# A change to a kernel

A Trainium2 kernel in raw Bass for eight cores. Each change is traced through the code before it is run; then its result is given, and at the end why.

## The inputs

From the reference program:

~~~python
D_MODEL = 1024
BATCH = 8
SEQ = 4096
DEPTH = 1
D_FF = 2816
D_A = D_MODEL
D_B = D_MODEL
GROUP = 128
CONV_A = 31
CONV_B = 3
EPS = 1e-6
SPLITS = (D_A, 2 * D_A, 2 * D_A + D_B, 2 * D_A + 2 * D_B, 2 * D_A + 3 * D_B, 2 * D_A + 3 * D_B + D_MODEL)
D_IN = 2 * D_A + 3 * D_B + 2 * D_MODEL
kernel_name = "macaron_gated_conformer_shortconv_hybrid"
def setup_inputs(seed: int = 0) -> dict:
    key = jax.random.key(seed)
    ks = jax.random.split(key, 24)
    f32 = jnp.float32
    def nrm(k, shape, fan_in):
        return jax.random.normal(k, shape, f32) * (fan_in ** -0.5)
    def gain(k, shape):
        return 1.0 + 0.01 * jax.random.normal(k, shape, f32)
    L = DEPTH
    return {
        "x": jax.random.normal(ks[0], (BATCH, SEQ, D_MODEL), f32),
        "ffn1_norm": gain(ks[1], (L, D_MODEL)),
        "ffn1_w_gate": nrm(ks[2], (L, D_MODEL, D_FF), D_MODEL),
        "ffn1_w_up": nrm(ks[3], (L, D_MODEL, D_FF), D_MODEL),
        "ffn1_w_down": nrm(ks[4], (L, D_FF, D_MODEL), D_FF),
        "mix_norm": gain(ks[5], (L, D_MODEL)),
        "w_in": nrm(ks[6], (L, D_MODEL, D_IN), D_MODEL),
        "a_dw_w": nrm(ks[7], (L, CONV_A, D_A), CONV_A),
        "a_dw_b": 0.01 * jax.random.normal(ks[8], (L, D_A), f32),
        "a_ln_g": gain(ks[9], (L, D_A)),
        "a_ln_b": 0.01 * jax.random.normal(ks[10], (L, D_A), f32),
        "a_w_out": nrm(ks[11], (L, D_A, D_MODEL), D_A),
        "b_conv_w": nrm(ks[12], (L, CONV_B, D_B), CONV_B),
        "b_w_out": nrm(ks[13], (L, D_B, D_MODEL), D_B),
        "w_o": nrm(ks[14], (L, D_MODEL, D_MODEL), D_MODEL),
        "ffn2_norm": gain(ks[15], (L, D_MODEL)),
        "ffn2_w_gate": nrm(ks[16], (L, D_MODEL, D_FF), D_MODEL),
        "ffn2_w_up": nrm(ks[17], (L, D_MODEL, D_FF), D_MODEL),
        "ffn2_w_down": nrm(ks[18], (L, D_FF, D_MODEL), D_FF),
        "final_norm": gain(ks[19], (D_MODEL,)),
    }
~~~

## The kernel

This version passes the check below. Parts that the changes do not touch are left out, as marked.

~~~python
import numpy as np
import concourse.bass as bass
import concourse.mybir as mybir
from contextlib import ExitStack
from concourse.bass_utils import run_bass_kernel_spmd
F32 = mybir.dt.float32
BF16 = mybir.dt.bfloat16
ALU = mybir.AluOpType
AF = mybir.ActivationFunctionType
N_CORES = 8
D = 1024
KC = 8
SEQ = 4096
W = 1024
NB = W // 512
NT = SEQ // W
FF = 2816
FC = FF // 128
DN = 11
CA = 31
CB = 3
HA = CA - 1
HB = CB - 1
EPS = 1e-6
V_FFN1, V_MIX, V_FFN2, V_FINAL = 0, 8, 16, 24
V_ADWB, V_ALNG, V_ALNB, V_ADW = 32, 40, 48, 56
V_BCW = V_ADW + 8 * CA
NV = V_BCW + 8 * CB
RING = 6 // NB
NSLOT = 6
NFP = 5
NSTG = 8
NSQ = 2
NABUF = 2
# ... lines 35 to 40 stand in the diff
RESIDENT = [u for u in UNITS if u[:2] in ((0, 1), (NT - 1, 2))]
HALVED = [u[0] for n, ph in enumerate(PHASES) for u in ph[:1] if u[:2] == (n - 1, 2)]
def span(a):
    if isinstance(a, tuple) and len(a) == 3:
        return a[2] * 512, a[2] * 512 + 512
    return 0, W
def tile(a):
    return a[0] if isinstance(a, tuple) else a
def merged_key(t, e):
    return (t, 0, e) if t in HALVED else t
def parts(t, which):
    return [u for u in UNITS if u[:2] == (t, which)]
# ... lines 53 to 60 left out
    kind, i = pid_key
    if kind in ("gu1", "dn1"):
# ... lines 63 to 84 left out
    for (kind, i), n in PID.items():
        out[n] = np.concatenate(seqs[kind][16 * i:16 * i + 16], axis=1)
    return out
def pack_vecs(inp):
    v = np.zeros((128, NV), np.float32)
    def col(a):
        return np.asarray(a, np.float32).reshape(8, 128).T
# ... lines 92 to 101 left out
    v[:, V_BCW:V_BCW + 8 * CB] = bcw.reshape(CB, 8, 128).transpose(2, 1, 0).reshape(128, 8 * CB)
    return v
MM = 216.0 * NB
SLACK = 400.0
COST_PE = {"f": 16 * MM, "d": 22 * MM, "head": 16 * MM, "tail": 24 * MM, "g": 16 * MM, "m": 16 * MM, "o": 8 * MM,
# ... lines 107 to 113 stand in the diff
    pe = [0.0]
    dve = [0.0]
    taps = []
# ... lines 117 to 122 stand in the diff
    def put(kind, a, b=0):
        order.append((kind, a, b))
# ... lines 125 to 135 stand in the diff
            tap()
    def head():
        if heads and len(taps) <= 12:
            t, j = heads[0]
            if ready["um"] >= t and (t == 0 or ready["ln"] >= 8 * (t - 1) + j):
                heads.pop(0)
                fill(pe[0] + COST_PE["head"])
                put("head", t, j)
                taps.extend((t, j, k) for k in range(1, CA))
    def flush():
        while late and late[0][0] <= 0:
            put(*late.pop(0)[1])
    def main(kind, a, b):
        fill(pe[0] + cost(COST_PE, kind, a))
        put(kind, a, b)
        for x in late:
            x[0] -= 1
        flush()
        head()
        pe[0] = max(pe[0], dve[0] - (RING - 1) * 8 * MM)
    def unit(u, nxt, same, um_for, fin_for, merged):
# ... lines 157 to 163 stand in the diff
                late.append([2, ("os", merged, f + 1)])
                if f == 6:
# ... lines 166 to 171 stand in the diff
                if f == 5:
                    ready["um"] = 0
# ... lines 174 to 188 stand in the diff
                put("um", um_for, d - 1)
        if u == LAST:
            for x in late:
                x[0] = 0
            flush()
# ... lines 194 to 214 stand in the diff
                norm["l2"] = True
            elif norm["la"] == KC:
                put("lp", t, 0)
                put("lp", t, 1)
# ... lines 219 to 244 stand in the diff
        if t not in HALVED:
            for i in range(2):
                put("u", nxt, i)
            main("m", t, KC - 1)
# ... lines 249 to 254 left out
        else:
            main("m", t, KC - 1)
            for e in (0, 1):
                a = merged_key(t, e)
                for i in range(KC):
                    main("o", a, i)
                    late.append([2, ("os", a, i)])
                    if i == KC - 1:
                        late.append([2, ("ro", a, 0)])
# ... lines 264 to 274 stand in the diff
        if p == 0:
            heads.extend((0, j) for j in range(KC))
        for n, u in enumerate(ph):
            same = n + 1 < len(ph)
            nxt = UNITS[UNITS.index(u) + 1] if u != LAST else None
            um_for = p + 1 if not same and p + 1 < NT else None
            unit(u, nxt, same, um_for, fin_for, merged)
            merged = None
            fin_for = u if u[1] == 2 else None
        if p < NT:
            while heads and heads[0][0] == p:
                while len(taps) > 12:
                    tap()
                head()
            if p + 1 < NT:
                heads.extend((p + 1, j) for j in range(KC))
# ... lines 291 to 298 stand in the diff
        U_BUF[_u] = (_p + 1) % 2
class Tables:
    def __init__(self, sem):
        self.num = {}
# ... lines 303 to 306 left out
        num = self.num
        self.group = {}
        self.freed = []
        self.fp = {}
        self.fp_freed = []
        self.sq = {}
        self.stg = {}
        self.stg_list = []
        self.stg_prev = []
        entry, counts, owner = 0, [0] * NSTG, [None] * NSTG
        self.store = {}
# ... lines 318 to 320 left out
        for s in ORDER:
# ... lines 322 to 333 left out
            if fps:
                self.fp[s] = len(self.fp_freed)
                self.fp_freed += [(sem[k], v) for k, v in fps]
            if kind in ("xs", "ds", "os"):
                self.sq[s] = len(self.sq)
            if kind in ("rx", "rd", "ro"):
                self.root[s] = len(self.root) + 1
            if kind in ("xs", "ds", "os") and b == 0 or kind == "lp" and b == 0:
                self.stat[s] = len(self.stat_freed)
                if kind == "lp":
# ... lines 344 to 351 stand in the diff
                if entry % NSTG + wide > NSTG:
                    entry += 1
                e = entry % NSTG
                entry += wide
                counts[e] += 16
                self.stg[s] = (e, wide, counts[e])
                self.stg_list.append(s)
# ... lines 359 to 366 stand in the diff
        at = {}
        self.pos = {}
        for i, s in enumerate(ORDER):
            self.pos[s] = i
        for s in ORDER:
# ... lines 372 to 378 stand in the diff
                keys, own = [("tl", c) for c in range(24 * b // 16, (24 * b + 23) // 16 + 1)], (kind, a)
            elif kind in ("g", "m"):
                keys, own = [("gg" if kind == "g" else "yy", b)], (kind, a)
            elif kind == "o":
                keys, own = [("oo", b // 2)], (kind, a)
# ... lines 384 to 414 left out
        for key, n in self.slab.items():
            first.setdefault(n, self.pos[key[0]])
        for n in self.wb:
            self.back_at.setdefault(first[n], []).append(n)
# ... lines 419 to 427 stand in the diff
            return [("d", u, b) for u in parts(tile(a), 1)]
        if kind in ("u", "d") and a[1] == 2:
            return [("o", merged_key(a[0], e), b) for e in (a[2:] if a[0] in HALVED else (0,))]
        if kind == "fin":
# ... lines 432 to 438 stand in the diff
    nc = bass.Bass("TRN2", target_bir_lowering=False)
    xT = nc.dram_tensor("xT", [NT, KC, 128, W], F32, kind="ExternalInput").ap()
    wpack = nc.dram_tensor("wpack", [NSLAB, 128, SLABW], F32, kind="ExternalInput").ap()
    vecs_d = nc.dram_tensor("vecs", [128, NV], F32, kind="ExternalInput").ap()
    outT = nc.dram_tensor("outT", [NT, KC, 128, W], F32, kind="ExternalOutput").ap()
    wbf = nc.dram_tensor("wbf", [NSLAB, 128, SLABW], BF16).ap()
    hs = nc.dram_tensor("hs", [NT, KC, 128, W], F32).ap()
    with ExitStack() as st:
        def sb(name, shape, dt):
            return st.enter_context(nc.sbuf_tensor(name, shape, dt))
        ub = [sb("ub%d" % i, [128, KC, W], BF16) for i in range(2)]
        reg = sb("reg", [128, 24, W], BF16)
        acc = sb("acc", [128, KC, W], F32)
        abuf = [sb("abuf%d" % i, [128, HA + W], F32) for i in range(NABUF)]
        cxb = [sb("cx%d" % i, [128, HB + W], F32) for i in range(NCX)]
# ... lines 454 to 456 left out
        sq = [sb("sq%d" % i, [128, W], BF16) for i in range(NSQ)]
        fp = [sb("fp%d" % i, [128, W], F32) for i in range(NFP)]
        rsX = sb("rsX", [128, W], F32)
# ... lines 460 to 465 left out
        statp = [st.enter_context(nc.psum_tensor("pst%d" % i, [128, W], F32)) for i in range(2 // NB)]
        S = {k: st.enter_context(nc.semaphore("s_" + k)) for k in SEMS}
        s_load = [st.enter_context(nc.semaphore("s_load%d" % i)) for i in range(NSLOT)]
        s_cast = [st.enter_context(nc.semaphore("s_cast%d" % i)) for i in range(NSLOT)]
        s_stage = [st.enter_context(nc.semaphore("s_stage%d" % i)) for i in range(NSTG)]
# ... lines 471 to 477 stand in the diff
        act = [reg[:, f, :] for f in range(FC)]
        bact = [reg[:, j, :] for j in range(8)]
        aact = [reg[:, 8 + j, :] for j in range(8)]
        mm = [reg[:, 16 + j, :] for j in range(8)]
# ... lines 482 to 491 left out
        def staged(s):
            e, _, count = T.stg[s]
            return s_stage[e], count
        def chunk(s):
            e, wide, _ = T.stg[s]
            return stage[:, e * 512:(e + wide) * 512]
        def wblk(n, c):
# ... lines 499 to 509 stand in the diff
        def rs_for(s):
            kind, a, _ = s
            lo, hi = span(a)
            if kind == "um":
                return rsM[a % 2][:]
            if kind == "fin":
                return rs2[:, lo:hi]
            return (rsX if a[1] == 1 else rs2)[:, lo:hi]
        def root_for(s):
            kind, a, _ = s
            if kind == "um":
# ... lines 521 to 531 stand in the diff
        def roots_before(s):
            found = []
            for half in range(*span(s[1]), 512):
                prev = [o for o in ORDER[:T.pos[s]] if o[0] in ("rx", "rd", "ro") and span(o[1])[0] <= half < span(o[1])[1]
# ... lines 536 to 543 left out
        def tensor_program(pe):
            def block(out, lhs, rhs, first, last, a=None):
                lo, hi = span(a)
# ... lines 547 to 553 left out
            def warm(n):
                for _ in range(n):
                    pe.matmul(ring[RING - 1][:, 0:512], lhsT=ones[:], rhs=act[0][:, 0:512], start=True, stop=True)
            pe.wait_ge(S["ones"], 1)
            pe.wait_ge(S["zero"], 1)
            warm(8)
            for s in ORDER:
# ... lines 561 to 572 stand in the diff
                    else:
                        r = eight(ps(g), n, 0, u, a)
                    r.then_inc(S["gate"], 1)
                    if g + 1 >= RING:
                        pe.wait_ge(*T.freed[g + 1 - RING])
                    eight(ps(g + 1), n, 8, u, a).then_inc(S["up"], 1)
                elif kind == "d":
                    g = T.group[s]
                    pe.wait_ge(*T.freed[g - RING])
                    for f in range(FC):
# ... lines 583 to 588 left out
                        r = block(ps(g), wblk(n, c), act[f], f == 0, f == FC - 1, a)
                    r.then_inc(S["down"], 1)
                elif kind in ("xs", "ds", "os"):
                    if s in T.stat and T.stat[s]:
# ... lines 593 to 599 stand in the diff
                    u = [ub[a % 2][:, k, :] for k in range(KC)]
                    g = T.group[s]
                    pe.wait_ge(*landed(n))
                    if b == 0:
                        pe.wait_ge(S["um"], num["um", a, 7])
                    pe.wait_ge(*T.freed[g - RING])
                    eight(ps(g), n, 8, u).then_inc(S["ag"], 1)
                    pe.wait_ge(*T.freed[g + 1 - RING])
                    eight(ps(g + 1), n, 0, u).then_inc(S["av"], 1)
                elif kind == "tail":
                    u = [ub[a % 2][:, k, :] for k in range(KC)]
                    g = T.group[s]
                    for part, name in enumerate(("bxp", "bcp", "bb")):
                        pe.wait_ge(*T.freed[g + part - RING])
# ... lines 614 to 620 left out
                elif kind == "lp":
                    s0 = ("lp", a, 0)
                    g = T.group[s0]
                    if b == 0:
                        pe.wait_ge(*T.freed[g - RING])
                        pe.wait_ge(*T.stat_freed[T.stat[s] - 1])
                    for j in range(4 * b, 4 * b + 4):
                        pe.wait_ge(S["la"], 2 * num["la", a, j])
# ... lines 629 to 631 left out
                elif kind == "g":
# ... lines 633 to 636 left out
                    pe.wait_ge(*T.freed[g - RING])
                    eight(ps(g), n, 0, u).then_inc(S["ga"], 1)
                    pe.wait_ge(*T.freed[g + 1 - RING])
                    eight(ps(g + 1), n, 8, u).then_inc(S["gb"], 1)
                elif kind == "m":
# ... lines 642 to 644 left out
                    if b == 0:
                        pe.wait_ge(S["aact"], num["ln", a, 7])
                        pe.wait_ge(S["bact"], num["tail", a, 7])
                    pe.wait_ge(*T.freed[g - RING])
                    eight(ps(g), n, 0, aact).then_inc(S["ya"], 1)
                    pe.wait_ge(*T.freed[g + 1 - RING])
                    eight(ps(g + 1), n, 8, bact).then_inc(S["yb"], 1)
                elif kind == "o":
                    n = T.slab[s, ("oo", b // 2)]
                    g = T.group[s]
                    pe.wait_ge(*landed(n))
                    pe.wait_ge(*T.freed[g - RING])
                    for k in range(KC):
                        if b == 0 and (k == 0 or k > 5):
# ... lines 659 to 668 stand in the diff
                if kind in ("xs", "ds", "os"):
# ... lines 670 to 678 stand in the diff
                    elif kind == "ds":
                        d = ("d", a, b)
                        ac.wait_ge(S["h"], num[d])
                        src = acc[:, b, lo:hi] if a in RESIDENT else chunk(d)
                    else:
                        o = ("o", a, b)
                        ac.wait_ge(S["h2"], num[o])
                        src = acc[:, b, lo:hi] if tile(a) == NT - 1 else chunk(o)
# ... lines 687 to 692 stand in the diff
                    for p in roots_before(s):
                        ac.wait_ge(*scaled(p))
                    ac.wait_ge(S["stat"], T.sq[x, a, 7] + 1)
                    ac.activation(out=rs_of(s), in_=statp[0][:, lo:hi], func=AF.Sqrt, bias=EPS, scale=1.0).then_inc(S["root"], 1)
                elif kind == "f":
                    i = T.fp[s]
                    lo, hi = span(a)
                    if i >= NFP:
                        ac.wait_ge(*T.fp_freed[i - NFP])
                    ac.wait_ge(S["gate"], n)
                    ac.activation(out=fp[i % NFP][:, lo:hi], in_=ps(T.group[s])[:, lo:hi], func=AF.Silu).then_inc(S["silu"], 1)
                elif kind == "head":
                    i = T.fp[s]
                    buf = abuf[(n - 1) % NABUF]
                    ac.wait_ge(*T.fp_freed[i - NFP])
                    ac.wait_ge(S["ag"], n)
                    ac.activation(out=fp[i % NFP][:], in_=ps(T.group[s])[:], func=AF.Tanh, scale=0.5).then_inc(S["th"], 1)
                    if n > NABUF:
                        ac.wait_ge(S["tap"], HA * (n - NABUF))
# ... lines 712 to 716 left out
                    ac.activation(out=buf[:, 0:HA], in_=ahist[:, b, :], func=AF.Copy).then_inc(S["hin"], 1)
                    ac.wait_ge(S["glu"], n)
                    ac.wait_ge(S["hin"], n)
                    ac.activation(out=ahist[:, b, :], in_=buf[:, W:W + HA], func=AF.Copy).then_inc(S["hout"], 1)
                    if a == 0:
                        ac.wait_ge(S["half"], 1)
                        ac.wait_ge(S["um"], num["um", 0, 7])
                        ac.wait_ge(*stored(("d", (0, 1), b)))
                    else:
                        ac.wait_ge(S["aact"], num["ln", a - 1, b])
                    ac.activation(out=acc[:, b, :], in_=buf[:, 0:W], func=AF.Identity, scale=col(V_ADW + b * CA),
                                  bias=col(V_ADWB + b)).then_inc(S["tap0"], 1)
                elif kind == "tail":
                    i = T.fp[s]
                    buf = cxb[(n - 1) % NCX]
                    ac.wait_ge(*T.fp_freed[i - NFP])
                    ac.wait_ge(S["bxp"], n)
                    ac.activation(out=fp[i % NFP][:], in_=ps(T.group[s])[:], func=AF.Copy).then_inc(S["bx"], 1)
                    if n > NCX:
                        ac.wait_ge(S["bact"], n - NCX)
                    if a == 0:
                        ac.wait_ge(S["hist"], 2)
                    else:
                        ac.wait_ge(S["cout"], n - KC)
                    ac.activation(out=buf[:, 0:HB], in_=bhist[:, b, :], func=AF.Copy).then_inc(S["cin"], 1)
# ... lines 742 to 747 stand in the diff
                    ac.wait_ge(S["tap"], HA * num["head", a, b])
                    ac.activation(out=aact[b], in_=acc[:, b, :], func=AF.Square).then_inc(S["la"], 1)
                    ac.activation(out=mm[b], in_=acc[:, b, :], func=AF.Copy).then_inc(S["la"], 1)
                elif kind == "l1":
                    ac.wait_ge(S["lp"], 2 * n)
# ... lines 753 to 759 stand in the diff
                elif kind == "g":
                    i = T.fp[s]
                    ac.wait_ge(*T.fp_freed[i - NFP])
                    ac.wait_ge(S["ga"], n)
                    ac.activation(out=fp[i % NFP][:], in_=ps(T.group[s])[:], func=AF.Tanh, scale=0.5).then_inc(S["tha"], 1)
                    ac.wait_ge(*T.fp_freed[i + 1 - NFP])
                    ac.wait_ge(S["gb"], n)
                    ac.activation(out=fp[(i + 1) % NFP][:], in_=ps(T.group[s] + 1)[:], func=AF.Tanh, scale=0.5).then_inc(S["thb"], 1)
        def last_unit(t):
            return PHASES[t][-1]
        def vector_program(ve):
# ... lines 771 to 777 left out
            for s in ORDER:
                kind, a, b = s
                n = num[s]
                if kind == "f":
                    lo, hi = span(a)
# ... lines 783 to 788 left out
                    ve.tensor_tensor(out=act[b][:, lo:hi], in0=fp[T.fp[s] % NFP][:, lo:hi], in1=ps(T.group[s] + 1)[:, lo:hi],
                                     op=ALU.mult).then_inc(S["act"], 1)
                elif kind == "d":
                    lo, hi = span(a)
                    x = acc[:, b, lo:hi] if a in RESIDENT else chunk(s)
# ... lines 794 to 800 stand in the diff
                elif kind in ("rx", "rd", "ro"):
                    ve.wait_ge(S["root"], T.root[s])
                    ve.reciprocal(out=rs_of(s), in_=rs_of(s)).then_inc(S["rstd"], 1)
                elif kind in ("u", "um", "fin"):
                    ve.wait_ge(S["rstd"], T.root[root_for(s)])
                    if kind == "fin":
                        lo, hi = span(a)
                        if a not in RESIDENT:
                            ve.wait_ge(*staged(s))
                        src = acc[:, b, lo:hi] if a in RESIDENT else chunk(s)
                        out, gain = src, V_FINAL
                    elif kind == "um":
                        if b == 0 and a >= 2:
                            ve.wait_ge(S["gb"], num["g", a - 2, 7])
                        if b == 0:
                            ve.wait_ge(S["up"], num["f", um_after(a), FC - 1])
                        if a > 0:
                            ve.wait_ge(*staged(s))
                        out, gain = ub[a % 2][:, b, :], V_MIX
# ... lines 820 to 832 stand in the diff
                        else:
                            ve.wait_ge(*staged(s))
                            src = chunk(s)
                    ve.scalar_tensor_tensor(out=out, in0=src, scalar=col(gain + b), in1=rs_for(s), op0=ALU.mult,
                                            op1=ALU.mult).then_inc(S[kind], 1)
                elif kind == "head":
                    i = T.fp[s]
                    buf = abuf[(n - 1) % NABUF]
# ... lines 841 to 847 left out
                elif kind == "tap":
                    j, k = b
                    h = num["head", a, j]
                    buf = abuf[(h - 1) % NABUF]
                    if k == 1:
                        ve.wait_ge(S["tap0"], h)
                    else:
                        ve.wait_ge(S["tap"], n - 1)
                    ve.scalar_tensor_tensor(out=acc[:, j, :], in0=buf[:, k:k + W], scalar=col(V_ADW + j * CA + k),
                                            in1=acc[:, j, :], op0=ALU.mult, op1=ALU.add).then_inc(S["tap"], 1)
# ... lines 858 to 881 stand in the diff
                    ve.wait_ge(S["mean"], n)
                    ve.tensor_tensor(out=lnr, in0=nmr, in1=nmr, op=ALU.mult).then_inc(S["msq"], 1)
                    ve.wait_ge(S["msq"], n)
                    ve.tensor_tensor(out=lnr, in0=ps(T.group["lp", a, 0])[:], in1=lnr, op=ALU.subtract).then_inc(S["var"], 1)
# ... lines 886 to 892 left out
                elif kind == "ln":
                    ve.wait_ge(S["la"], 2 * num["la", a, b])
                    ve.tensor_tensor(out=acc[:, b, :], in0=acc[:, b, :], in1=lnr, op=ALU.mult).then_inc(S["lmul"], 1)
                    ve.wait_ge(S["lmul"], n)
                    ve.wait_ge(S["nmr"], num["l2", a, 0])
                    ve.tensor_tensor(out=acc[:, b, :], in0=acc[:, b, :], in1=nmr, op=ALU.add).then_inc(S["ladd"], 1)
                elif kind == "m":
# ... lines 900 to 902 left out
                    ve.wait_ge(S["tha"], num["g", a, b])
                    ve.wait_ge(S["ya"], n)
                    ve.scalar_tensor_tensor(out=p[:], in0=p[:], scalar=1.0, in1=ps(g)[:], op0=ALU.add, op1=ALU.mult).then_inc(S["t1"], 1)
                    ve.wait_ge(S["thb"], num["g", a, b])
                    ve.wait_ge(S["yb"], n)
                    ve.scalar_tensor_tensor(out=q[:], in0=q[:], scalar=1.0, in1=ps(g + 1)[:], op0=ALU.add, op1=ALU.mult).then_inc(S["t2"], 1)
                    if b == 0:
                        ve.wait_ge(S["ladd"], num["ln", a, 7])
                    ve.wait_ge(S["t1"], n)
                    ve.wait_ge(S["t2"], n)
                    ve.tensor_tensor(out=mm[b], in0=p[:], in1=q[:], op=ALU.add).then_inc(S["mm"], 1)
                elif kind == "o":
                    ve.wait_ge(*staged(s))
                    ve.wait_ge(S["out"], n)
                    lo, hi = span(a)
                    out = acc[:, b, lo:hi] if tile(a) == NT - 1 else chunk(s)
                    if tile(a) == NT - 1:
                        ve.wait_ge(S["aact"], num["ln", tile(a), b])
# ... lines 921 to 926 stand in the diff
                t = p[0] - 1
                return (S["yb"], num["m", t, 7]) if f == 0 else (S["out"], num["o", merged_key(t, 1), 7])
            if i == 0 or f > 0 or UNITS[i - 1][:2] == u[:2]:
# ... lines 930 to 941 left out
        def gpsimd_program(po):
            for i, s in enumerate(ORDER):
                kind, a, b = s
                for n in T.load_at.get(i, []):
                    if T.casts[n]:
                        if n >= NSLOT:
# ... lines 948 to 975 stand in the diff
                    sp.wait_ge(*landed(n))
                    if w >= NWB:
                        sp.wait_ge(s_back[w % NWB], 16 * (w // NWB))
                    sp.dma_start(out=wbf[PID[T.slabs[n]]], in_=slots[n % NSLOT][:]).then_inc(s_back[w % NWB], 16)
                for n in T.load_at.get(i, []):
                    if not T.casts[n]:
                        key = T.slabs[n]
                        sp.wait_ge(*T.released[n - NSLOT][:2])
                        if n - NSLOT in T.wb:
                            sp.wait_ge(*written(T.slabs[n - NSLOT]))
                        sp.wait_ge(*written(key))
                        sp.dma_start(out=slots[n % NSLOT][:], in_=wbf[PID[key]]).then_inc(s_load[n % NSLOT], 16)
                for m in T.stage_at.get(i, []):
                    t = T.stg_list[m]
                    kind, a, b = t
                    for o in T.stg_prev[m]:
                        if o[0] == "xs":
                            sp.wait_ge(S["sq"], T.sq[o] + 1)
                        elif o[0] in ("u", "um"):
                            sp.wait_ge(S[o[0]], num[o])
                        elif o in T.store:
                            sp.wait_ge(*stored(o))
                            if o[0] == "d":
                                sp.wait_ge(S["sq"], T.sq["ds", o[1], o[2]] + 1)
                            elif o[0] == "o":
                                sp.wait_ge(S["sq"], T.sq["os", o[1], o[2]] + 1)
                        else:
                            sp.wait_ge(S["h2"], num[o])
                    for o in T.sources(t):
                        sp.wait_ge(*stored(o))
                    lo, hi = span(a)
# ... lines 1007 to 1011 left out
                if s[:2] == ("fin", LAST):
                    lo, hi = span(LAST)
# ... lines 1014 to 1040 left out
~~~

## The check

Each version is built for the chip and then run in the instruction-level simulator with its race detector on. The run must end, and the outputs must be finite and agree with the reference within bounds. A version can fail by a data race, a semaphore race, a deadlock, NaN or inf, wrong values, a read of memory that it has not written, or a refusal by the build. The simulator fills memory that was never written with NaN and refuses most reads of bytes that still belong to an earlier tile. The race detector takes semaphore waits and drains, with what follows from them, as order. Queue order serves between TensorE's matmuls and transposes, except in the row-tile case below; on another engine it does not order a compute instruction's write after an earlier compute instruction's read, whatever the distance. It also counts as data races, when nothing orders them, two engines on one PSUM bank and 32-partition quadrant, reads included; two matmuls from different row tiles of one tiling mode into one bank and quadrant; and two Pool instructions in which different Q7 cores both read or both write the same 16 partitions, the cores being counted from each operand's start partition. A wait on an engine's compute instruction covers its earlier compute instructions. Most reads of SBUF or PSUM bytes last written under another tensor's name are refused, padding included.

## Change 1, to the kernel above

~~~diff
--- before.py
+++ after.py
@@ -35,6 +35,8 @@
 NCX = 1
 NST = 8
 NWB = 6
+NHEAD = 4
+LANDS = 8000.0
 PHASES = [[(1, 1), (2, 1)], [(3, 1, 0), (0, 2)], [(3, 1, 1), (1, 2)], [(2, 2, 0), (2, 2, 1)], [(3, 2, 0), (3, 2, 1)]]
 UNITS = [(0, 1)] + [u for ph in PHASES for u in ph]
 LAST = UNITS[-1]
@@ -107,7 +109,7 @@
            "xs": MM, "ds": MM, "os": MM, "lp": 8 * MM}
 _TT = (W + 145) / 0.96
 _ST = (W + 207) / 0.96
-COST_DVE = {"f": _TT, "d": _TT, "u": _ST, "um": _ST, "fin": _ST, "head": _TT, "tail": 2 * _TT + 2 * _ST + (W / 2 + 150) / 0.96,
+COST_DVE = {"f": _TT, "d": _TT, "u": _ST, "um": _ST, "fin": _ST, "head": _TT, "tail": _TT, "tb": 2 * _ST + _TT,
             "l1": 3 * _TT, "l2": W * 6.4 + _TT, "ln": 2 * _TT, "m": 3 * _TT, "o": _TT, "rx": W * 6.4, "rd": W * 6.4, "ro": W * 6.4}
 def plan():
     order = []
@@ -117,6 +119,7 @@
     heads = []
     late = []
     ready = {"um": -1, "ln": -1}
+    clock = []
     def cost(table, kind, a):
         c = table.get(kind, 0.0)
         return c / 2 + (80.0 if table is COST_DVE else 0.0) if c and span(a) != (0, W) else c
@@ -125,11 +128,17 @@
         pe[0] += cost(COST_PE, kind, a)
         if kind in COST_DVE:
             at = pe[0] if kind in COST_PE else 0.0
+            if kind == "tail":
+                at -= 8 * MM
             dve[0] = max(dve[0], at) + cost(COST_DVE, kind, a)
+        if kind == "sw":
+            ready["ln"] = 8 * a + b
+        clock.append((pe[0], dve[0]))
     def tap():
         t, j, k = taps.pop(0)
         order.append(("tap", t, (j, k)))
         dve[0] += _ST
+        clock.append((pe[0], dve[0]))
     def fill(until):
         dve[0] = max(dve[0], pe[0])
         while taps and dve[0] + _ST <= until + SLACK:
@@ -157,7 +166,7 @@
         first_xs = 3 if merged is None else 11
         every = 2 if merged is None else 1
         other = nxt is not None and nxt[:2] == u[:2] and same
-        for f in range(FC):
+        for f in range(NHEAD if u == (0, 1) else 0, FC):
             main("f", u, f)
             if merged is not None and f < 7:
                 main("o", merged, f + 1)
@@ -166,6 +175,7 @@
                     late.append([2, ("ro", merged, 0)])
             if fin_for is not None and 1 <= f < 9:
                 put("fin", fin_for, f - 1)
+                late.append([2, ("fs", fin_for, f - 1)])
             if u == (1, 1) and 2 <= f < 6:
                 put("um", 0, 2 * f - 4)
                 put("um", 0, 2 * f - 3)
@@ -174,15 +184,17 @@
             if other and 6 <= f < 14:
                 put("u", nxt, f - 6)
             if nxt is not None and nxt[1] == 1 and nxt[2:] != (1,):
+                if u == (0, 1):
+                    first_xs, every = NHEAD + 1, 1
                 if first_xs <= f < first_xs + 8 * every and (f - first_xs) % every == 0:
                     put("xs", nxt[0], (f - first_xs) // every)
                 if f == 20:
                     put("rx", nxt[0])
         for d in range(KC):
             main("d", u, d)
-            late.append([1, ("ds", u, d)])
+            late.append([2, ("ds", u, d)])
             if d == KC - 1:
-                late.append([1, ("rd", u, 0)])
+                late.append([2, ("rd", u, 0)])
             if same and not other:
                 put("u", nxt, d)
             elif um_for is not None and d > 0:
@@ -194,21 +206,14 @@
             for k in range(KC):
                 put("fin", u, k)
     def mixer(t, nxt, um_for, fin_for):
-        fill(pe[0] + COST_PE["tail"])
-        put("tail", t, 0)
-        if um_for is not None:
-            put("um", um_for, KC - 1)
-            ready["um"] = um_for
-        for x in late:
-            x[0] = 0
-        flush()
+        whole = [0]
         norm = {"la": 0, "lp": False, "l2": False, "ln": 0}
-        def norm_step(forced):
+        def norm_step(forced, many=2):
             if norm["l2"]:
-                for _ in range(3):
+                for _ in range(many):
                     if norm["ln"] < KC:
                         put("ln", t, norm["ln"])
-                        ready["ln"] = 8 * t + norm["ln"]
+                        late.append([1, ("sw", t, norm["ln"])])
                         norm["ln"] += 1
             elif norm["lp"]:
                 put("l2", t)
@@ -219,26 +224,42 @@
                 put("l1", t)
                 norm["lp"] = True
             else:
-                while forced and taps:
+                while forced and taps and taps[0][0] == t:
                     tap()
-                whole = taps[0][1] if taps else KC
                 for _ in range(4):
-                    if norm["la"] < whole:
+                    if norm["la"] < whole[0]:
                         put("la", t, norm["la"])
                         norm["la"] += 1
-        norm_step(False)
-        for j in range(1, KC):
-            main("tail", t, j)
+        for j in range(KC):
+            whole[0] = taps[0][1] if taps and taps[0][0] == t else KC
+            fill(pe[0] + COST_PE["tail"] - 8 * MM)
+            put("tail", t, j)
+            for x in late:
+                x[0] -= 1
+            if j == 0 and um_for is not None:
+                put("um", um_for, KC - 1)
+                ready["um"] = um_for
+            flush()
             norm_step(j >= 3)
+            if taps:
+                tap()
+            put("tb", t, j)
+            if j >= 3:
+                head()
+            pe[0] = max(pe[0], dve[0] - (RING - 1) * 8 * MM)
         main("g", t, 0)
-        norm_step(True)
+        norm_step(True, 3)
         for i in range(1, KC):
             main("g", t, i)
-            norm_step(True)
+            if i == 1:
+                norm_step(True, KC)
+                for x in late:
+                    x[0] = 0
+                flush()
             if fin_for is not None:
-                put("fin", fin_for, i - 1)
-                if i == KC - 1:
-                    put("fin", fin_for, i)
+                for k in range(i - 1, i + 1 if i == KC - 1 else i):
+                    put("fin", fin_for, k)
+                    late.append([2, ("fs", fin_for, k)])
             if i < KC - 1:
                 main("m", t, i - 1)
         main("m", t, KC - 2)
@@ -264,11 +285,14 @@
                     if e == 1 and i >= 4:
                         put("u", nxt, 2 * i - 8)
                         put("u", nxt, 2 * i - 7)
-    for k in range(KC):
-        put("xs", 0, k)
-    put("rx", 0)
-    for k in range(KC):
-        put("u", (0, 1), k)
+    for e in (0, 1):
+        for k in range(KC):
+            put("xs", (0, 0, e), k)
+        put("rx", (0, 0, e))
+        for k in range(KC):
+            put("u", (0, 1, e), k)
+        for f in range(NHEAD):
+            main("f", (0, 1, e), f)
     unit((0, 1), (1, 1), True, None, None, None)
     fin_for = merged = None
     for p, ph in enumerate(PHASES):
@@ -291,8 +315,8 @@
             mixer(p, PHASES[p + 1][0], p + 1 if p + 1 < NT else None, fin_for)
             fin_for = None
             merged = None if p in HALVED else p
-    return order
-ORDER = plan()
+    return order, clock
+ORDER, CLOCK = plan()
 U_BUF = {(0, 1): 1}
 for _p, _ph in enumerate(PHASES):
     for _u in _ph:
@@ -344,8 +368,8 @@
                     self.stat_freed.append((sem["mean"], n // 2 + 1))
                 else:
                     self.stat_freed.append((sem["root"], len(self.root) + 1))
-            staged = kind in ("xs", "um", "fin") or kind in ("u", "d") and a not in RESIDENT or kind == "o"
-            if kind in ("xs", "um") and a == 0 or kind == "fin" and a in RESIDENT:
+            staged = kind in ("xs", "um", "fin") or kind in ("u", "d") and a[:2] != (0, 1) and a not in RESIDENT or kind == "o"
+            if kind in ("xs", "um") and tile(a) == 0 or kind == "fin" and a in RESIDENT:
                 staged = False
             if staged:
                 wide = (span(a)[1] - span(a)[0]) // 512
@@ -359,8 +383,8 @@
                 self.stg_prev.append([o for n, o in enumerate(owner[e:e + wide]) if o is not None and (n == 0 or o != owner[e])])
                 for n in range(wide):
                     owner[e + n] = s
-            if kind == "d" and a[:2] != (NT - 1, 2) or kind == "fin" and a != LAST or kind == "o" and tile(a) != NT - 1:
-                self.store[s] = len(self.store)
+            if kind == "ds" and a[:2] != (NT - 1, 2) or kind == "fs" or kind == "os" and tile(a) != NT - 1:
+                self.store[{"ds": "d", "fs": "fin", "os": "o"}[kind], a, b] = len(self.store)
         self.slabs = []
         self.slab = {}
         self.released = []
@@ -372,7 +396,7 @@
             kind, a, b = s
             if kind in ("f", "d"):
                 keys = [("gu%d" % a[1], b)] if kind == "f" else [("dn%d" % a[1], c) for c in range(22 * b // 16, (22 * b + 21) // 16 + 1)]
-                own = (kind, a)
+                own = (kind, (0, 1) if a[:2] == (0, 1) else a)
             elif kind == "head":
                 keys, own = [("hd", b)], (kind, a)
             elif kind == "tail":
@@ -419,9 +443,16 @@
         self.stage_at = {}
         at = 0
         for m, s in enumerate(self.stg_list):
-            i = max([self.pos[o] + 1 for o in self.stg_prev[m]] + [self.pos[o] + 12 for o in self.sources(s)] + [0])
-            at = max(at, min(i, self.pos[s]))
+            free = max([self.after(o, 1000.0 if o[0] in ("xs", "u", "um") or o not in self.store else LANDS) for o in self.stg_prev[m]]
+                       + [self.after(o, LANDS) for o in self.sources(s)] + [0])
+            at = max(at, min(free, self.pos[s]))
             self.stage_at.setdefault(at, []).append(m)
+    def after(self, s, ns):
+        i = self.pos[s]
+        until = max(CLOCK[i]) + ns
+        while i < len(ORDER) - 1 and CLOCK[i][0] < until:
+            i += 1
+        return i
     def sources(self, s):
         kind, a, b = s
         if kind == "um" or kind == "o":
@@ -432,7 +463,7 @@
             return [("d", a, b)]
         return []
 SEMS = ["gate", "up", "silu", "act", "down", "h", "av", "ag", "th", "hin", "hout", "tap0", "glu", "tap", "bxp", "bcp", "bb",
-        "bx", "cin", "cout", "cx", "v", "bact", "ga", "gb", "tha", "thb", "ya", "yb", "t1", "t2", "mm", "out", "h2",
+        "bx", "cin", "cout", "cx", "v0", "v", "bact", "ga", "gb", "tha", "thb", "ya", "yb", "t1", "t2", "mm", "out", "h2",
         "sq", "stat", "root", "rstd", "u", "um", "fin", "la", "lp", "mean", "msq", "var", "lvar", "lroot", "lrs", "nmr", "lmul", "ladd", "aact",
         "ones", "zero", "hist", "vec", "half"]
 def build():
@@ -471,7 +502,7 @@
         s_store = [st.enter_context(nc.semaphore("s_store%d" % i)) for i in range(NST)]
         s_out = st.enter_context(nc.semaphore("s_final"))
         s_back = [st.enter_context(nc.semaphore("s_back%d" % i)) for i in range(NWB)]
-        s_x0 = [st.enter_context(nc.semaphore("s_x%d" % i)) for i in range(KC)]
+        s_x0 = [st.enter_context(nc.semaphore("s_x%d" % i)) for i in range(2 * KC)]
         T = Tables(S)
         num = T.num
         H = W // 2
@@ -499,11 +530,13 @@
             return slots[n % NSLOT][:, (c % 16) * 128:(c % 16 + 1) * 128]
         def col(c):
             return vecs[:, c:c + 1]
+        def u_buf(a):
+            return 1 if a[:2] == (0, 1) else U_BUF[a]
         def rs_of(s):
             kind, a, _ = s
             lo, hi = span(a)
             if kind == "rx":
-                return rsX[:]
+                return rsX[:, lo:hi]
             if kind == "ro":
                 return rs2[:, lo:hi]
             return (rsM[a[0] % 2] if a[1] == 1 else rs2)[:, lo:hi]
@@ -521,11 +554,13 @@
                 return ("rd", parts(a, 1)[-1], 0)
             if kind == "fin":
                 return ("rd", a, 0)
+            if a[:2] == (0, 1):
+                return ("rx", (0, 0, a[2]), 0)
             return ("rx", a[0], 0) if a[1] == 1 else ("ro", merged_key(*(a + (0,))[::2]), 0)
         def scaled(s):
             kind, a, _ = s
             if kind == "rx":
-                return S["u"], num["u", parts(a, 1)[-1], 7]
+                return S["u"], num["u", parts(a, 1)[-1] if tile(a) == a else (0, 1, 1), 7]
             if kind == "ro":
                 return S["u"], num["u", parts(tile(a), 2)[-1] if tile(a) == a else (a[0], 2, a[2]), 7]
             return (S["um"], num["um", a[0], 7]) if a[1] == 1 else (S["fin"], num["fin", a, 7])
@@ -561,12 +596,12 @@
                 kind, a, b = s
                 if kind == "f":
                     n = T.slab[s, ("gu%d" % a[1], b)]
-                    u = [ub[U_BUF[a]][:, k, :] for k in range(KC)]
+                    u = [ub[u_buf(a)][:, k, :] for k in range(KC)]
                     g = T.group[s]
                     pe.wait_ge(*landed(n))
                     if g >= RING:
                         pe.wait_ge(*T.freed[g - RING])
-                    if b == 0:
+                    if b == 0 and a != (0, 1):
                         for k in range(KC):
                             pe.wait_ge(S["u"], num["u", a, k])
                             r = block(ps(g), wblk(n, k), u[k], k == 0, k == KC - 1, a)
@@ -593,7 +628,7 @@
                         pe.wait_ge(*T.stat_freed[T.stat[s] - 1])
                     pe.wait_ge(S["sq"], T.sq[s] + 1)
                     block(statp[0], ones[:], sq[T.sq[s] % NSQ][:], b == 0, b == KC - 1, a).then_inc(S["stat"], 1)
-                    if kind == "xs" and a == 0 and b % 2 == 1:
+                    if kind == "xs" and a == (0, 0, 0) and b % 2 == 1:
                         warm(2 if b < 7 else 10)
                 elif kind == "head":
                     n = T.slab[s, ("hd", b)]
@@ -659,10 +694,16 @@
                             pe.wait_ge(S["mm"], num["m", tile(a), max(k, 5)])
                         r = block(ps(g), wblk(n, 8 * (b % 2) + k), mm[k], k == 0, k == KC - 1, a)
                     r.then_inc(S["out"], 1)
+        def store(ac, s, dst, src):
+            m = T.store[s]
+            if m >= NST:
+                ac.wait_ge(s_store[m % NST], 16 * (m // NST))
+            ac.dma_start(out=dst, in_=src).then_inc(s_store[m % NST], 16)
         def scalar_program(ac):
             ac.dma_start(out=vecs[:], in_=vecs_d).then_inc(S["vec"], 16)
-            for k in (1, 3, 5, 7):
-                ac.dma_start(out=acc[:, k, :], in_=xT[0, k]).then_inc(s_x0[k], 16)
+            for e in (0, 1):
+                for k in (1, 3, 5, 7):
+                    ac.dma_start(out=acc[:, k, e * H:(e + 1) * H], in_=xT[0, k, :, e * H:(e + 1) * H]).then_inc(s_x0[8 * e + k], 16)
             for s in ORDER:
                 kind, a, b = s
                 n = num[s]
@@ -670,9 +711,9 @@
                     i = T.sq[s]
                     lo, hi = span(a)
                     if kind == "xs":
-                        if a == 0:
-                            ac.wait_ge(s_x0[b], 16)
-                            src = acc[:, b, :]
+                        if tile(a) == 0:
+                            ac.wait_ge(s_x0[8 * a[2] + b], 16)
+                            src = acc[:, b, lo:hi]
                         else:
                             ac.wait_ge(*staged(s))
                             src = chunk(s)
@@ -687,6 +728,15 @@
                     if i >= NSQ:
                         ac.wait_ge(S["stat"], i - NSQ + 1)
                     ac.activation(out=sq[i % NSQ][:, lo:hi], in_=src, func=AF.Square).then_inc(S["sq"], 1)
+                    if kind == "ds" and d in T.store:
+                        store(ac, d, hs[a[0], b, :, lo:hi], src)
+                    elif kind == "os" and o in T.store:
+                        store(ac, o, hs[tile(a), b, :, lo:hi], src)
+                elif kind == "fs":
+                    fin = ("fin", a, b)
+                    lo, hi = span(a)
+                    ac.wait_ge(S["fin"], num[fin])
+                    store(ac, fin, outT[a[0], b, :, lo:hi], acc[:, b, lo:hi] if a in RESIDENT else chunk(fin))
                 elif kind in ("rx", "rd", "ro"):
                     x = {"rx": "xs", "rd": "ds", "ro": "os"}[kind]
                     lo, hi = span(a)
@@ -742,6 +792,8 @@
                     ac.wait_ge(S["cx"], n)
                     ac.wait_ge(S["cin"], n)
                     ac.activation(out=bhist[:, b, :], in_=buf[:, W:W + HB], func=AF.Copy).then_inc(S["cout"], 1)
+                    ac.wait_ge(*T.fp_freed[i + 1 - NFP])
+                    ac.activation(out=fp[(i + 1) % NFP][:], in_=buf[:, 0:W], func=AF.Copy, scale=col(V_BCW + b * CB)).then_inc(S["v0"], 1)
                 elif kind == "la":
                     unit = last_unit(a)
                     ac.wait_ge(S["down"], num["d", unit, 7])
@@ -753,7 +805,7 @@
                     ac.activation(out=nmr, in_=statp[0][:], func=AF.Copy).then_inc(S["mean"], 1)
                     ac.wait_ge(S["lvar"], n)
                     ac.activation(out=lnr, in_=lnr, func=AF.Sqrt, bias=EPS, scale=1.0).then_inc(S["lroot"], 1)
-                elif kind == "ln":
+                elif kind == "sw":
                     ac.wait_ge(S["ladd"], n)
                     ac.activation(out=aact[b], in_=acc[:, b, :], func=AF.Silu, bias=col(V_ALNB + b),
                                   scale=col(V_ALNG + b)).then_inc(S["aact"], 1)
@@ -794,7 +846,7 @@
                     if a not in RESIDENT:
                         ve.wait_ge(*staged(s))
                     elif b == 0:
-                        ve.wait_ge(S["sq"], T.sq["xs", 0, 7] + 1 if a == (0, 1) else T.sq["os", merged_key(*(a + (0,))[::2]), 7] + 1)
+                        ve.wait_ge(S["sq"], T.sq["xs", (0, 0, 1), 7] + 1 if a == (0, 1) else T.sq["os", merged_key(*(a + (0,))[::2]), 7] + 1)
                     ve.wait_ge(S["down"], n)
                     ve.scalar_tensor_tensor(out=x, in0=ps(T.group[s])[:, lo:hi], scalar=0.5, in1=x, op0=ALU.mult,
                                             op1=ALU.add).then_inc(S["h"], 1)
@@ -820,13 +872,13 @@
                         src = chunk(s) if a > 0 else acc[:, b, :]
                     else:
                         if b == 0:
-                            if a != (0, 1):
+                            if a[:2] != (0, 1):
                                 ve.wait_ge(*u_after(a))
-                            else:
+                            elif a[2] == 0:
                                 ve.wait_ge(S["vec"], 16)
                         lo, hi = span(a)
-                        out, gain = ub[U_BUF[a]][:, b, lo:hi], V_FFN1 if a[1] == 1 else V_FFN2
-                        if a in RESIDENT:
+                        out, gain = ub[u_buf(a)][:, b, lo:hi], V_FFN1 if a[1] == 1 else V_FFN2
+                        if a in RESIDENT or a[:2] == (0, 1):
                             src = acc[:, b, lo:hi]
                             if a[1] == 2:
                                 ve.wait_ge(S["h2"], num["o", merged_key(*(a + (0,))[::2]), b])
@@ -858,24 +910,27 @@
                 elif kind == "tail":
                     i = T.fp[s]
                     g = T.group[s]
-                    buf, v = cxb[(n - 1) % NCX], fp[(i + 1) % NFP]
-                    wc = V_BCW + b * CB
+                    buf = cxb[(n - 1) % NCX]
                     if n > NCX:
                         ve.wait_ge(S["cout"], n - NCX)
+                        ve.wait_ge(S["v0"], n - NCX)
                     ve.wait_ge(S["bx"], n)
                     ve.wait_ge(S["bcp"], n)
                     ve.tensor_tensor(out=buf[:, HB:HB + W], in0=fp[i % NFP][:], in1=ps(g + 1)[:], op=ALU.mult).then_inc(S["cx"], 1)
-                    ve.wait_ge(*T.fp_freed[i + 1 - NFP])
-                    ve.wait_ge(S["cin"], n)
-                    ve.wait_ge(S["cx"], n)
-                    ve.tensor_scalar_mul(out=v[:], in0=buf[:, 0:W], scalar1=col(wc)).then_inc(S["v"], 1)
+                elif kind == "tb":
+                    i = T.fp["tail", a, b]
+                    g = T.group["tail", a, b]
+                    buf, v = cxb[(n - 1) % NCX], fp[(i + 1) % NFP]
+                    wc = V_BCW + b * CB
+                    ve.wait_ge(S["v0"], n)
                     for k in (1, 2):
-                        ve.wait_ge(S["v"], 3 * (n - 1) + k)
+                        if k == 2:
+                            ve.wait_ge(S["v"], 2 * n - 1)
                         ve.scalar_tensor_tensor(out=v[:], in0=buf[:, k:k + W], scalar=col(wc + k), in1=v[:], op0=ALU.mult,
                                                 op1=ALU.add).then_inc(S["v"], 1)
                     if b == 0:
                         ve.wait_ge(S["down"], num["d", last_unit(a), 7])
-                    ve.wait_ge(S["v"], 3 * n)
+                    ve.wait_ge(S["v"], 2 * n)
                     ve.wait_ge(S["bb"], n)
                     ve.tensor_tensor(out=bact[b], in0=v[:], in1=ps(g + 2)[:], op=ALU.mult).then_inc(S["bact"], 1)
                 elif kind == "l1":
@@ -921,6 +976,8 @@
                     ve.scalar_tensor_tensor(out=out, in0=ps(T.group[s])[:, lo:hi], scalar=0.5, in1=chunk(s), op0=ALU.mult,
                                             op1=ALU.add).then_inc(S["h2"], 1)
         def before_unit(u, f):
+            if u[:2] == (0, 1):
+                return None
             i = UNITS.index(u)
             p = [n for n, ph in enumerate(PHASES) if u == ph[0]]
             if p and p[0] > 0:
@@ -948,28 +1005,16 @@
                             po.wait_ge(*T.released[n - NSLOT][:2])
                             if n - NSLOT in T.wb:
                                 po.wait_ge(*written(T.slabs[n - NSLOT]))
-                        if n in (0, 1):
-                            po.wait_ge(s_x0[4 * n + 2], 16)
-                            po.wait_ge(s_x0[4 * n + 3], 16)
+                        if n == 0:
+                            po.wait_ge(s_x0[6], 16)
+                            po.wait_ge(s_x0[7], 16)
+                        elif n == 1:
+                            po.wait_ge(s_x0[8 + 6], 16)
                         po.dma_start(out=slots[n % NSLOT][:], in_=wpack[PID[T.slabs[n]]]).then_inc(s_cast[n % NSLOT], 16)
-                if s in T.store:
-                    m = T.store[s]
-                    lo, hi = span(a)
-                    if m >= NST:
-                        po.wait_ge(s_store[m % NST], 16 * (m // NST))
-                    if kind == "d":
-                        po.wait_ge(S["h"], num[s])
-                        src, dst = acc[:, b, lo:hi] if a in RESIDENT else chunk(s), hs[a[0], b, :, lo:hi]
-                    elif kind == "o":
-                        po.wait_ge(S["h2"], num[s])
-                        src, dst = chunk(s), hs[tile(a), b, :, lo:hi]
-                    else:
-                        po.wait_ge(S["fin"], num[s])
-                        src, dst = acc[:, b, lo:hi] if a in RESIDENT else chunk(s), outT[a[0], b, :, lo:hi]
-                    po.dma_start(out=dst, in_=src).then_inc(s_store[m % NST], 16)
         def sync_program(sp):
-            for k in (0, 2, 4, 6):
-                sp.dma_start(out=acc[:, k, :], in_=xT[0, k]).then_inc(s_x0[k], 16)
+            for e in (0, 1):
+                for k in (0, 2, 4, 6):
+                    sp.dma_start(out=acc[:, k, e * H:(e + 1) * H], in_=xT[0, k, :, e * H:(e + 1) * H]).then_inc(s_x0[8 * e + k], 16)
             for i, s in enumerate(ORDER):
                 for n in T.back_at.get(i, []):
                     w = T.wb[n]
~~~

### Trace

1. Hunks in order.
   - Constants `NHEAD`, `LANDS`; `COST_DVE` splits "tail" and "tb"; `clock` parallels `order`.
   - `unit`: f of (0,1) starts at 4, new "fs" items, "ds"/"rd" delay 1 to 2, xs for tile 1 from f=5.
   - `mixer`: each tail is followed by norm steps, a tap and "tb"; "ln" is split into "ln" and "sw"; the forced flush moves.
   - Prologue: xs, rx, u and f 0..3 of tile 0 in two 512-column halves.
   - `Tables`: staged and store keys, slab owner, `after`.
   - `s_x0` 8 to 16; `u_buf`, `rs_of`, `root_for`, `scaled` learn halves.
   - Stores move from Pool to the Activation queue.
   - First conv tap moves to ScalarE with semaphore "v0"; "v" counts 2 per tail.

2. Clock alignment. `put` and `tap` each append once to `order` and once to `clock`; head, main and flush go through `put`. Lengths agree, so `CLOCK[i]` is valid.

3. Prologue inputs. For e=1, k=5 the queue writes `acc[:, 5, 512:1024]` and raises `s_x0[13]`; "xs" waits `s_x0[8 * a[2] + b]` = 13 and reads `lo:hi` = 512:1024. The DVE "u" reads acc with no DMA wait of its own. Is that ordered? It waits "rstd", which follows root, stat and all eight sq, each after its `s_x0`. Ordered. Only e=0 waits "vec"; e=1 follows on the same engine.

4. rsX halves. "rx" (0,0,0) writes 0:512, (0,0,1) writes 512:1024, and `rs_for` slices the same columns. The later rx of tile 1 overwrites both; `scaled` gives `num["u", (0,1,1), 7]`, which covers the earlier u of half 0.

5. PE in the prologue. f (0,1,0) b=0 waits u per k; (0,1,1) likewise. The full unit starts at b=4, so its moving operand, both halves of ub[1], is already awaited by PE. `warm` writes ring[2] and reads act[0] only during (0,0,0), ahead of every f; the later act[0] writer follows "gate" from the same in-order PE. acc is rewritten by d (0,1) after `S["down"]`, which PE raises after u of both halves, and after sq of ("xs",(0,0,1),7).

6. Keys. num["f",(0,1),0..3] no longer exist. The d loop's act waits are left out; the shown uses are `num["f", um_after(a), FC - 1]`, which exists, and `before_unit` returns early for (0,1). The slab-reuse lines are also left out; the owner is folded to (0,1) for f, so the four gu slabs can be shared by both halves. Neither is guessed at.

7. Tail n=1. ACT: bx, cin, waits cx and cin, cout, then v0 = fp slot i+1. DVE: cx; later tb waits v0≥1, stt k=1 makes v=1; k=2 waits 2n-1 = 1, makes 2; then waits 2n = 2, writes bact. Middle n=4: v goes 7, 8. Last n=32: 63, 64. Counts match the increments.

8. cx buffer, NCX=1. Does tail n+1 overwrite buf while someone reads it? The cx write waits cout n and v0 n (ScalarE readers); its own tb readers ended at the DVE wait v≥2n. ACT's cin write of columns 0:2 waits bact n, itself after v0 and v. The RAW of tb on buf goes through v0, which ACT issued after cx and cin. Closed by `ve.wait_ge(S["v"], 2 * n)`.

9. PSUM ring of 3 with tb apart. Tail j takes three tiles; the bb tile is freed by bact in tb j. Between tail j and tb j only "lp" may take a group, and that tile was tail j's bxp, freed by the bx copy. The next tail's needs (cx j, bact j, the lp reader in l1/l2) all stand earlier in ORDER than tail j+1, except the l2 consumer if l1 fell at j and l2 at j+1: tail j+1's third tile is the lp tile. l2 is the step after l1, placed behind tail j+1. Which item frees that group is in left-out lines; the var subtract that reads it stands in the l1 branch as printed, with the "lvar" wait on ACT's l1 too, so the tile frees in l1. No cycle follows.

10. v0's fp wait on ACT: fp_freed[i+1-5] is two tails back, or an f/head entry; all earlier work.

11. Norm chain. Worst case 42 taps remain: whole is about 6, la 4, 2, none; the forced step at j=3 drains this tile's taps, j=4 finishes la, j=5 lp and l1, j=6 l2, j=7 two ln, g0 three, g1 the rest through `norm_step(True, KC)`. The flush then emits all "sw" before m 0, which waits aact of ln 7. lp cannot come before j=2, and rd (delay 2) is flushed at j=1, so statp has its root behind it. `ready["ln"]` is raised at "sw", so the next tile's tap0 follows the read of acc.

12. Delayed stores against staging. With d and u (or um) each two entries of eight, d_{k+2} reuses d_k's entries, yet ds_k stands after d_{k+2}. Deadlock? SP waits stored(d_k). ACT reaches ds_k needing h of d_k and stat of ds_{k-2}, which PE runs after d_k, before d_{k+1}. Nothing there needs d_{k+2}. At the mixer um 7 reuses d6; ds_6 follows tail 0, whose DVE part precedes um 7. It closes too. fin/fs: at most 2 entries per f against a delay of two mains; o halves with two u give 6 entries in two mains, under 8.

13. SP stalls at `after` positions could hold weight loads. ds_6 follows f0 on ACT; load positions are not printed, but six slots of prefetch put f0's load ahead of that stall.

14. Stores. `T.store` numbers follow ds/fs/os in ORDER, the ACT order; each reuse of a semaphore waits 16*(m//8). ACT has waited h, h2 or fin before each DMA, and restaging waits stored and sq. head(0) waits stored of d (0,1); all ds of that unit are flushed by f1 of (1,1), while heads open at f=5. um 0 at f=2 likewise comes after rd.

15. Operands. v0 is an fp32 SBUF copy with a [128,1] scale, which the Trainium skill says ScalarE's affine takes as a per-partition pointer. The stores are plain fp32 DMAs from ACT, so neither cast nor transpose. Semaphores total near 115 of the 256 on the core, of which some are reserved.

16. Weighing. No unordered access or cycle was found. The riskiest new access is ScalarE's v0 reading buf beside DVE rewriting it, closed by `ve.wait_ge(S["v0"], n - NCX)`. What remains open is in left-out key lookups. The forecast is a pass.

Verdict before the run: it passes the check (chance of passing: 75 in 100).

### Result

The version passed the check. It also gave the right result on a Trainium2 chip.

## Why change 1 passed

A near version failed with a semaphore race:

~~~text
SemaphoreRace: Activation (I-16039) waits for semaphore $194 s_x0 >= 16, which can be met by SP (I-23916) (incremented it to 16) and also by SP (I-23920) (incremented it to 32): on hardware the wait may pass after either.
~~~

From that version to this one (the hunks that bear on the fault; 2 others are left out):

~~~diff
--- before.py
+++ after.py
@@ -499,5 +503,5 @@
         s_out = st.enter_context(nc.semaphore("s_final"))
         s_back = [st.enter_context(nc.semaphore("s_back%d" % i)) for i in range(NWB)]
-        s_x0 = [st.enter_context(nc.semaphore("s_x%d" % i)) for i in range(KC)]
+        s_x0 = [st.enter_context(nc.semaphore("s_x%d" % i)) for i in range(2 * KC)]
         T = Tables(S)
         num = T.num
@@ -700,5 +704,5 @@
             for e in (0, 1):
                 for k in (1, 3, 5, 7):
-                    ac.dma_start(out=acc[:, k, e * H:(e + 1) * H], in_=xT[0, k, :, e * H:(e + 1) * H]).then_inc(s_x0[k], 16)
+                    ac.dma_start(out=acc[:, k, e * H:(e + 1) * H], in_=xT[0, k, :, e * H:(e + 1) * H]).then_inc(s_x0[8 * e + k], 16)
             for s in ORDER:
                 kind, a, b = s
@@ -709,5 +713,5 @@
                     if kind == "xs":
                         if tile(a) == 0:
-                            ac.wait_ge(s_x0[b], 16 * (a[2] + 1))
+                            ac.wait_ge(s_x0[8 * a[2] + b], 16)
                             src = acc[:, b, lo:hi]
                         else:
@@ -1006,10 +1010,10 @@
                             po.wait_ge(s_x0[7], 16)
                         elif n == 1:
-                            po.wait_ge(s_x0[6], 32)
+                            po.wait_ge(s_x0[8 + 6], 16)
                         po.dma_start(out=slots[n % NSLOT][:], in_=wpack[PID[T.slabs[n]]]).then_inc(s_cast[n % NSLOT], 16)
         def sync_program(sp):
             for e in (0, 1):
                 for k in (0, 2, 4, 6):
-                    sp.dma_start(out=acc[:, k, e * H:(e + 1) * H], in_=xT[0, k, :, e * H:(e + 1) * H]).then_inc(s_x0[k], 16)
+                    sp.dma_start(out=acc[:, k, e * H:(e + 1) * H], in_=xT[0, k, :, e * H:(e + 1) * H]).then_inc(s_x0[8 * e + k], 16)
             for i, s in enumerate(ORDER):
                 for n in T.back_at.get(i, []):
~~~

The easiest place to break was the start-up load of tile 0, now two DMAs per chunk. SP issues `acc[:, 0, 0:512]` and later `acc[:, 0, 512:1024]` with no wait between. `.then_inc(s_x0[8 * e + k], 16)` raises semaphore 0 for one and 8 for the other. Each gets a single increment, so `ac.wait_ge(s_x0[8 * a[2] + b], 16)` can be met by one DMA only.

The near version used `s_x0[k]` for both halves and waited for `16 * (a[2] + 1)`. Its message names `s_x0`: Activation's wait for 16 can be met by SP I-23916 (to 16) or I-23920 (to 32). The name `"s_x%d"` makes this k = 0. In the near version's lines only two DMAs raise that semaphore, the two halves of k = 0, and SP issues them four DMAs apart, as the ids are; so the message names those two halves.

The rule comes from the message: a wait must not be open to an increment that it did not count and that is ordered neither after the wait nor after the increments it counted. The Trainium skill's DMA page gives the reason: a DMA's engines finish independently, so two in-flight DMAs on one semaphore can fill 16 before the first has landed. The Square could then read columns not yet loaded; that was not run on the chip. The two hunks left out are not printed here; the message names only this semaphore.

The trace in hindsight. The deciding step is 3: it gives half 1 of k = 5 index 13, raised by that DMA alone, but never asks whether two DMAs share a count. Step 16 ranks the `v0` reader as riskiest, while the near version's fault lay in `s_x0`.

Step 5 is false: "only during (0,0,0)". `warm(8)` also runs before the ORDER loop; that too precedes every f, so its conclusion holds. Step 15's "near 115" recounts to 110: 59 in `SEMS` plus 6 + 6 + 8 + 8 + 1 + 6 + 16 = 51.

Steps 6 and 9 rested on left-out lines, and step 13 partly on a guess about prefetch; the pass settles these for this build.

To carry over. When one load is split into several DMAs that are in flight together, check that each part a consumer awaits separately has its own semaphore, or that the first is awaited before the second is issued.
